# A change to a kernel

A Trainium2 kernel in Tile for eight cores. Each change is traced through the code before it is run; then its result is given, and at the end why.

## The inputs

From the reference program:

~~~python
D_MODEL = 1024
BATCH = 1
SEQ = 2048
DEPTH = 1
D_MIX = 2 * D_MODEL
D_SSD = D_MIX // 2
SSD_HEAD_DIM = 64
SSD_HEADS = D_SSD // SSD_HEAD_DIM
SSD_GROUPS = 2
HEADS_PER_GROUP = SSD_HEADS // SSD_GROUPS
D_STATE = 128
SSD_CONV = 4
CHUNK = 128
D_XBC = D_SSD + 2 * SSD_GROUPS * D_STATE
D_CF = D_MIX - D_SSD
CF_KERNEL = 31
D_FF = 4 * D_MODEL
D_IN_PROJ = D_SSD + D_XBC + SSD_HEADS + 2 * D_CF
EPS = 1e-5
kernel_name = "hymba_style_ssd_conformer_hybrid"
_first_inputs = setup_float32
_narrow_inputs = setup_float32
~~~

The reference program's inputs, by name, type and shape, before any split over the cores:

~~~text
x: bfloat16 [1, 2048, 1024]
c: bfloat16 [1, 1024]
w_ada: bfloat16 [1, 1024, 6144]
b_ada: bfloat16 [1, 6144]
norm_mix_w: bfloat16 [1, 1024]
w_in: bfloat16 [1, 1024, 4624]
conv_ssd_w: bfloat16 [1, 4, 1536]
conv_ssd_b: bfloat16 [1, 1536]
dt_bias: bfloat16 [1, 16]
a_log: bfloat16 [1, 16]
d_skip: bfloat16 [1, 16]
ssd_norm_w: bfloat16 [1, 1024]
conv_cf_w: bfloat16 [1, 31, 1024]
conv_cf_b: bfloat16 [1, 1024]
cf_ln_w: bfloat16 [1, 1024]
cf_ln_b: bfloat16 [1, 1024]
w_out: bfloat16 [1, 2048, 1024]
norm_mlp_w: bfloat16 [1, 1024]
w_mlp1: bfloat16 [1, 1024, 4096]
w_mlp2: bfloat16 [1, 4096, 1024]
norm_final_w: bfloat16 [1024]
~~~

## The kernel

This version passes the check below. Parts that the changes do not touch are left out, as marked.

~~~python
import contextlib
import random
import concourse.bass as bass
import concourse.tile as tile
from concourse import mybir
from concourse.kernels.custom_comms.operand import get_peer_info
from concourse.libnrt import ArmIdentity
F32 = mybir.dt.float32
BF = mybir.dt.bfloat16
AF = mybir.ActivationFunctionType
OP = mybir.AluOpType
AX = mybir.AxisListType
P = 128
D = 1024
KB = 8
T = 256
HALO = 32
TE = T + HALO
SEQ = 2048
DFF = 4096
NH = 16
EPS = 1e-5
GROUPS = [list(range(8))]
C_Z, C_XBC, C_DT, C_A, C_B, C_END = 0, 1024, 2560, 2576, 3600, 4624
def input_shard_spec():
    ax = ("core_a", "core_b", "hbm")
    return {
        "w_ada": (None, ax, None),
        "c": (None, ax),
    }
class Arena:
    def __init__(self, pool, limit):
        self.pool, self.limit, self.specs, self.off = pool, limit, {}, {}
    def want(self, name, shape, dtype, t0, t1, at=None):
        n = 1
        for s in shape[1:]:
            n *= s
        size = (n * mybir.dt.size(dtype) + 31) // 32 * 32
        self.specs[name] = (shape, dtype, t0, t1, size, at)
    def pack(self):
        fixed = [(n, v) for n, v in self.specs.items() if v[5] is not None]
        free = [(n, v) for n, v in self.specs.items() if v[5] is None]
        rng = random.Random(1)
        best = None
        for trial in range(400):
            if trial == 0:
                keys = {n: -v[4] for n, v in free}
            elif trial == 1:
                keys = {n: -v[4] * (v[3] - v[2] + 1) for n, v in free}
            else:
                keys = {n: -v[4] * (v[3] - v[2] + 20) ** rng.choice((0, 0.5, 1)) * rng.uniform(0.4, 1) for n, v in free}
            placed, offs, peak = [], {}, 0
            for name, (_, _, t0, t1, size, at) in fixed + sorted(free, key=lambda kv: keys[kv[0]]):
                off = at
                if off is None:
                    off = 0
                    for o, s, a, b in sorted(placed):
# ... lines 58 to 64 left out
                peak = max(peak, off + size)
            if best is None or peak < best[0]:
                best = (peak, offs)
        assert best[0] <= self.limit, (best[0], self.limit)
        self.off = best[1]
    def __call__(self, name):
        shape, dtype, _, _, _, _ = self.specs[name]
        return self.pool.tile(list(shape), dtype, name=name, tag=name, offset=self.off[name])
def kernel(tc, ins, outs):
    nc = tc.nc
    out = outs[0]
    x, w_in = ins["x"], ins["w_in"]
    V, S, G, PE, SY = nc.vector, nc.scalar, nc.gpsimd, nc.tensor, nc.sync
    with (
        tc.tile_pool(name="big", bufs=1) as big,
        tc.psum_pool(name="pmm", bufs=4) as pmm,
        tc.psum_pool(name="pr", bufs=2) as pr,
        tc.psum_pool(name="pt", bufs=2) as pt,
        tc.tile_pool(name="dram", bufs=1, space=bass.MemoryType.DRAM) as dram,
        contextlib.ExitStack() as stack,
    ):
        stack.enter_context(tc.manual_schedule(engines={mybir.EngineType.SP, mybir.EngineType.Pool, mybir.EngineType.DVE,
                                                       mybir.EngineType.Activation, mybir.EngineType.PE}))
        A = Arena(big, 207 * 1024)
        W = A.want
        W("wxbc", [P, KB, 1552], BF, 0, 39, at=0)
        W("wglu", [P, KB, 2048], BF, 0, 69, at=24832)
        W("wz", [P, KB, 1024], BF, 0, 84, at=24832 + 32768)
        for i in range(8):
            W(f"w1_{i}", [P, KB, 512], BF, 45 if i < 3 else 70 if i < 7 else 85, 139, at=i * 8192)
        W("wo0", [P, 8, 1024], BF, 0, 119, at=74240)
        W("wo1", [P, 8, 1024], BF, 0, 119, at=74240 + 16384)
        for i in range(4):
            W(f"w2_{i}", [P, 4, 1024], BF, 120, 159, at=74240 + i * 8192)
        for i in range(4, 8):
            W(f"w2_{i}", [P, 4, 1024], BF, 105, 159)
        W("identb", [P, P], BF, 0, 200)
        W("identf", [P, P], F32, 0, 200)
        W("onesb", [P, 4], BF, 0, 200)
        W("params", [P, 108], F32, 0, 200)
        W("scw", [P, 48], F32, 0, 13)
        W("hdb", [16, 2], BF, 0, 10)
        W("dskipb", [P, 8], BF, 0, 24)
        W("cin", [P, 1], BF, 0, 5)
        W("warm", [P, 1], F32, 0, 5)
        W("mod", [P, 48], F32, 0, 200)
        W("amix", [P, 8], F32, 0, 200)
        W("amlp", [P, 8], F32, 0, 200)
        W("gmix", [P, D], BF, 70, 130)
        W("gmlp", [P, D], BF, 70, 200)
        W("wf", [P, D], BF, 70, 200)
        W("xt", [P, 2, D], BF, 0, 16)
        W("xr", [P, 2, D], BF, 85, 130)
        W("x2", [P, 2, D], F32, 110, 200)
        W("mhalf", [P, 8], F32, 0, 200)
        W("smallf", [P, 64], F32, 0, 200)
        W("halom", [P, 8], F32, 0, 12)
        W("dskip", [P, 8], F32, 0, 74)
        W("hd", [16, 4], F32, 0, 18)
        W("prow", [56, P], BF, 0, 5)
        W("prowb", [52, P], BF, 0, 24)
        W("prow2", [48, P], BF, 0, 12)
        W("ca", [P, 8], F32, 0, 5)
        W("cab", [P, 2], BF, 0, 30)
        W("wada0", [P, 2048], BF, 0, 8)
        W("wada1", [P, 4096], BF, 0, 24)
        W("mp0", [P, 16], F32, 0, 10)
        W("mp1", [P, 32], F32, 0, 24)
        W("ms0", [16, P], F32, 0, 10)
        W("ms1", [16, 2, P], F32, 0, 24)
        W("mr0", [P, P], F32, 0, 10)
        W("mr1", [P, 2, P], F32, 0, 74)
        W("xh", [HALO, D], BF, 0, 10)
        W("sqj", [P, D], BF, 0, 10)
        W("xs", [P, 2, D], BF, 0, 10)
        W("xsh", [HALO, D], BF, 0, 10)
        W("hT", [P, KB, TE], BF, 10, 84)
        W("dtv", [16, T], F32, 12, 24)
        W("la", [16, T], F32, 12, 24)
        W("acs", [16, T], F32, 12, 24)
        W("wst", [16, T], F32, 12, 24)
        W("onesr", [16, T], F32, 0, 24)
        W("acs3", [80, T], BF, 0, 62)
        W("midb", [16, T], BF, 12, 24)
        W("dgd", [16, 16], F32, 12, 24)
        W("acsr", [16, T], F32, 12, 24)
        W("selc", [80, 16], BF, 0, 62)
        W("tokp", [P, 6, 16], F32, 12, 62)
        W("E", [P, NH, 384], BF, 33, 74)
        for i in range(2):
            W(f"seg{i}", [P, 2, 2, P], F32, 33, 62)
        W("EA", [P, NH, T], BF, 33, 90)
        W("Dt", [P, NH], F32, 12, 30)
        W("dgx", [P, 48, P], BF, 0, 24)
        W("xbT", [P, 12, 260], BF, 15, 24)
        W("xbS", [P, 12, T], BF, 15, 74)
        W("cbm", [P, 2, 384], BF, 25, 74)
        W("trim", [P, P], BF, 0, 30)
        W("btok", [P, 2, 2, P], BF, 25, 30)
        W("xdt", [P, 2, D], BF, 25, 74)
        W("xw", [P, 2, D], BF, 25, 30)
        W("pay", [P, 8, 132], BF, 25, 30)
        W("rcv", [P, 8, 132], BF, 25, 50)
        W("hs", [P, 8, P], F32, 33, 50)
        W("pre", [P, 8, P], BF, 33, 60)
        W("hin", [P, 8, P], BF, 33, 90)
        W("y1", [P, KB, T], BF, 33, 90)
        for i in range(2):
            W(f"th{i}", [P, TE], F32, 33, 69)
        W("uT", [P, KB, TE], BF, 33, 74)
        W("U4", [P, 32, 284], BF, 33, 74)
        W("ccr", [32, D], BF, 0, 18)
        W("sel16", [P, 16], F32, 0, 74)
        W("gmb", [P, 48], BF, 0, 74)
        W("cw", [P, 256], F32, 0, 62)
        W("m32", [P, 32], BF, 0, 62)
        W("cfw", [P, 256, 32], BF, 0, 74)
        W("sz", [P, KB, T], BF, 70, 90)
# ... lines 183 to 206 left out
        W("x2b2", [P, 256], F32, 121, 200)
        for i, n in enumerate((512, 256, 256)):
            W(f"mo1{i}", [P, n], F32, 140, 200)
            W(f"ob1{i}", [P, n], BF, 140, 200)
# ... lines 211 to 214 left out
        def ps(pool, shape, dtype=F32):
            tag = {id(pmm): "mm", id(pr): "r", id(pt): "t"}[id(pool)]
            tp_n[0] += 1
            return pool.tile(list(shape), dtype, tag=tag, name=f"{tag}{tp_n[0]}")
        SYNC = mybir.DependencyInfo(mybir.DependencyClass.Sync, mybir.DependencyReason.DATA)
        bulk_q = []
        def bulk(dst, src):
            ins_ = SY.dma_start(out=dst, in_=src)
            if len(bulk_q) >= 3:
                tc.add_manual_dep(ins_.ins, bulk_q[-3].ins.name, SYNC, reason="paced load")
            bulk_q.append(ins_)
            return ins_
        identf = A("identf")
        G.memset(identf[:], 0.0)
        G.affine_select(out=identf[:], in_=identf[:], compare_op=OP.not_equal, fill=1.0,
                        base=0, pattern=[[-1, P]], channel_multiplier=1)
        identb = A("identb")
        V.tensor_copy(identb[:], identf[:])
        smallf = A("smallf")
        V.memset(smallf[:, 0:4], 1.0)
        halom = A("halom")
        G.memset(halom[:], 1.0)
        G.memset(halom[:, 0:1], 0.0)
        mhalf = A("mhalf")
        G.memset(mhalf[:], -0.5)
        onesb = A("onesb")
        for j, v in enumerate((1.0, 1.0 / 512, 1.0 / D)):
            G.memset(onesb[:, j:j + 1], v)
        onesr = A("onesr")
# ... lines 244 to 251 left out
        sel16 = A("sel16")
        V.tensor_reduce(out=sel16[:], in_=identf[:].rearrange("p (r q) -> p q r", q=16), axis=AX.X, op=OP.add)
        trim = A("trim")
        G.memset(trim[:], 1.0)
        G.affine_select(out=trim[:], in_=trim[:], compare_op=OP.is_ge, fill=0.0,
                        base=0, pattern=[[1, P]], channel_multiplier=-1)
# ... lines 258 to 262 left out
        ca, cin = A("ca"), A("cin")
        SY.dma_start(out=cin[:], in_=ins["c"].rearrange("o k -> k o"), allow_slow_non_contiguous=True)
        pid_s = nc.sync.partition_id()
        pid_v = nc.vector.partition_id()
        wada0, wada1 = A("wada0"), A("wada1")
        S.dma_start(out=wada0[:], in_=ins["w_ada"][0, :, 0:2048])
        prow, prowb, prow2 = A("prow"), A("prowb"), A("prow2")
        r0 = 0
        PO = {}
        prm = []
        for nm, cnt in (("b_ada", 48), ("norm_mix_w", 8), ("norm_mlp_w", 8), ("conv_ssd_b", 12),
                        ("ssd_norm_w", 8), ("conv_cf_b", 8), ("cf_ln_w", 8), ("cf_ln_b", 8)):
            prm.append((nm, r0, cnt))
            PO[nm] = r0
            r0 += cnt
        def load_prm(eng, lst):
            for nm, r, cnt in lst:
                dst = prow[r:r + cnt, :] if r < 56 else prowb[r - 56:r - 56 + cnt, :]
                eng.dma_start(out=dst, in_=ins[nm][0, :].rearrange("(b p) -> b p", p=P))
        warm = A("warm")
        V.memset(warm[:], 0.0)
        S.activation(out=warm[:], in_=warm[:], func=AF.Exp)
        S.activation(out=ca[:, 0:1], in_=cin[:], func=AF.Tanh, scale=0.5)
        xt = A("xt")
        xh = A("xh")
        for t in range(2):
            SY.dma_start(out=xt[:, t, :], in_=x[0, bass.ds(pid_s * T + t * P, P), :])
        SY.dma_start(out=xh[:], in_=x[0, bass.ds((pid_s * T + (SEQ - HALO)) % SEQ, HALO), :])
        ccr = A("ccr")
        V.memset(ccr[0:1, :], 0.0)
        wxbc, wglu, wz = A("wxbc"), A("wglu"), A("wz")
        w3 = w_in[0].rearrange("(kb p) c -> p kb c", p=P)
        SY.dma_start(out=wxbc[:, :, 1536:1552], in_=w3[:, :, C_DT:C_A])
        hd, hdb = A("hd"), A("hdb")
        load_prm(SY, prm[0:2])
        SY.dma_start(out=prow2[:], in_=ins["conv_ssd_w"][0].rearrange("k (b p) -> (k b) p", p=P))
        V.tensor_scalar(out=ca[:, 1:2], in0=ca[:, 0:1], scalar1=0.5, scalar2=0.5, op0=OP.mult, op1=OP.add)
        cab = A("cab")
        V.tensor_tensor(out=cab[:, 0:1], in0=ca[:, 1:2], in1=cin[:], op=OP.mult)
        params = A("params")
        scw = A("scw")
        mod = A("mod")
        def warm_pe(n, cols, pool=pmm):
            pw = ps(pool, [P, 512])
            for _ in range(n):
                PE.matmul(pw[:, 0:cols], lhsT=wada0[:, 0:P], rhs=wada0[:, 0:cols], start=True, stop=True)
        def mod_partial(wt, nblk, mp, ms, between):
            pm = ps(pt, [P, nblk])
            for j in range(nblk):
                PE.matmul(pm[:, j:j + 1], lhsT=wt[:, j * P:(j + 1) * P], rhs=cab[:, 0:1], start=True, stop=True)
            V.tensor_copy(mp[:], pm[:])
            between()
            nh = nblk // 16
            pm2 = ps(pt, [16, nh, P])
            for i in range(nh):
                PE.transpose(pm2[:, i, :], mp[:, i * 16:(i + 1) * 16], identf[:])
            msv = ms[:] if nh == 2 else ms[:].unsqueeze(1)
            return V.tensor_copy(msv, pm2[:])
        @contextlib.contextmanager
        def exchange(dst):
            with tc.collective(replica_groups=GROUPS, shared_outs=[dst], sems=1) as cc:
                def send(src, **kw):
                    inc = cc.remote_dma_broadcast_einops(dst, src, remote_sem=cc.sems[0], **kw)
                    cc.wait_inc(cc.sems[0], inc, acquire=[dst])
                yield send
        def mod_finish(nblk, mr, lo):
            pm3 = ps(pt, [P, nblk])
            for i in range(nblk // 16):
                src = mr[:, i, :] if nblk == 32 else mr[:]
                PE.matmul(pm3[:, i * 16:(i + 1) * 16], lhsT=src, rhs=sel16[:], start=True, stop=True)
            V.tensor_tensor(out=mod[:, lo:lo + nblk], in0=pm3[:], in1=params[:, lo:lo + nblk], op=OP.add)
        mp0, ms0, mr0 = A("mp0"), A("ms0"), A("mr0")
        with exchange(mr0[:]) as send:
            pm = ps(pt, [P, 16])
            for j in range(16):
                PE.matmul(pm[:, j:j + 1], lhsT=wada0[:, j * P:(j + 1) * P], rhs=cab[:, 0:1], start=True, stop=True)
            S.copy(mp0[:], pm[:])
            warm_pe(1, 512)
            pm2 = ps(pt, [16, P])
            PE.transpose(pm2[:], mp0[:], identf[:])
            ms_copy = S.copy(ms0[:], pm2[:])
            warm_pe(1, 512)
            send(ms0[:], repeat="R p f -> S (R p) f")
        first = bulk(wxbc[:, :, 1024:1280], w3[:, :, C_XBC + 1024:C_XBC + 1280])
        tc.add_manual_dep(first.ins, ms_copy.ins.name, SYNC, reason="behind the first exchange")
        bulk(wxbc[:, :, 1280:1536], w3[:, :, C_XBC + 1280:C_XBC + 1536])
        load_prm(SY, prm[3:4])
        for j, nm in enumerate(("dt_bias", "a_log")):
            SY.dma_start(out=hdb[:, j:j + 1], in_=ins[nm][0, :].rearrange("(h o) -> h o", o=1),
                         allow_slow_non_contiguous=True)
        SY.dma_start(out=ccr[1:32, :], in_=ins["conv_cf_w"][0])
        load_prm(SY, prm[2:3] + prm[4:8])
        for q in range(4):
            bulk(wxbc[:, :, q * 256:(q + 1) * 256], w3[:, :, C_XBC + q * 256:C_XBC + (q + 1) * 256])
        for q in range(2):
            bulk(wada1[:, q * 2048:(q + 1) * 2048], ins["w_ada"][0, :, 2048 + q * 2048:4096 + q * 2048])
        dskip, dskipb = A("dskip"), A("dskipb")
        for hh in range(2):
            SY.dma_start(
                out=dskipb[hh * 64:(hh + 1) * 64, :],
                in_=ins["d_skip"][0, :].rearrange("(b h) -> h b", h=2)[hh:hh + 1, :].broadcast_to([64, 8]),
                allow_slow_non_contiguous=True)
        for q in range(4):
            for b, c0 in ((1, C_B), (0, C_A)):
                bulk(wglu[:, :, b * D + q * 256:b * D + (q + 1) * 256], w3[:, :, c0 + q * 256:c0 + (q + 1) * 256])
        for q in range(4):
            bulk(wz[:, :, q * 256:(q + 1) * 256], w3[:, :, q * 256:(q + 1) * 256])
        wo = [A("wo0"), A("wo1")]
        wov = ins["w_out"][0].rearrange("(kb p) c -> p kb c", p=P)
        def load_wo(i):
            for q in range(4):
                bulk(wo[i][:, 2 * q:2 * q + 2, :], wov[:, 8 * i + 2 * q:8 * i + 2 * q + 2, :])
        for q in (1, 0):
            load_wo(q)
        xs, xsh = A("xs"), A("xsh")
        sqj = A("sqj")
        ss = smallf
        def rstd_cols(dst, src, n, p=P):
            V.tensor_scalar(out=dst, in0=src, scalar1=EPS, scalar2=None, op0=OP.add)
            G.tensor_tensor(out=dst, in0=dst, in1=mhalf[0:p, 0:n], op=OP.pow)
        def rstd_sum(dst, a, b):
            V.scalar_tensor_tensor(out=dst, in0=a, scalar=EPS, in1=b, op0=OP.add, op1=OP.add)
            G.tensor_tensor(out=dst, in0=dst, in1=mhalf[:, 0:1], op=OP.pow)
        V.scalar_tensor_tensor(out=sqj[:], in0=xt[:, 0, :], scalar=1.0 / D, in1=xt[:, 0, :], op0=OP.mult, op1=OP.mult,
                               accum_out=ss[:, 0:1])
        S.activation(out=xs[:, 1, :], in_=xt[:, 1, :], func=AF.Square, scale=1.0 / 32, accum_out=ss[:, 1:2])
        rstd_cols(ss[:, 4:5], ss[:, 0:1], 1)
        V.scalar_tensor_tensor(out=sqj[0:HALO, 0:512], in0=xh[:, 0:512], scalar=1.0 / D, in1=xh[:, 0:512],
                               op0=OP.mult, op1=OP.mult, accum_out=ss[0:HALO, 2:3])
        S.activation(out=xsh[:, 512:D], in_=xh[:, 512:D], func=AF.Square, scale=1.0 / 32, accum_out=ss[0:HALO, 3:4])
        G.tensor_scalar(out=ss[:, 5:6], in0=ss[:, 1:2], scalar1=EPS, scalar2=None, op0=OP.add)
        G.tensor_tensor(out=ss[:, 5:6], in0=ss[:, 5:6], in1=mhalf[:, 0:1], op=OP.pow)
        V.tensor_scalar(out=xs[:, 0, :], in0=xt[:, 0, :], scalar1=ss[:, 4:5], scalar2=None, op0=OP.mult)
        V.scalar_tensor_tensor(out=ss[0:HALO, 6:7], in0=ss[0:HALO, 2:3], scalar=EPS, in1=ss[0:HALO, 3:4],
                               op0=OP.add, op1=OP.add)
        G.tensor_tensor(out=ss[0:HALO, 6:7], in0=ss[0:HALO, 6:7], in1=mhalf[0:HALO, 0:1], op=OP.pow)
        V.tensor_scalar(out=xs[:, 1, :], in0=xt[:, 1, :], scalar1=ss[:, 5:6], scalar2=None, op0=OP.mult)
        warm_pe(1, 512)
        pp = ps(pr, [P, 56], BF)
        PE.transpose(pp[:], prow[:], identb[0:56, 0:56])
        V.tensor_copy(params[:, 0:56], pp[:])
        pp2 = ps(pr, [P, 48], BF)
        PE.transpose(pp2[:], prow2[:], identb[0:48, 0:48])
        V.tensor_copy(scw[:], pp2[:])
        dgx = A("dgx")
        def dgx_build(eng, i):
            eng.tensor_tensor(out=dgx[:, 4 * i:4 * i + 4, :], in0=identb[:].unsqueeze(1).broadcast_to([P, 4, P]),
                              in1=scw[:, 4 * i:4 * i + 4].unsqueeze(2).broadcast_to([P, 4, P]), op=OP.mult)
        for i in (2, 5, 8, 11, 0, 3, 6, 9, 1, 4, 7, 10):
            dgx_build(G, i)
        warm_pe(6, 128)
        pxs = [ps(pmm, [P, 2, TE], BF) for _ in range(4)]
        def x_cols(k, t):
            cs = slice(k * P, (k + 1) * P)
            if t < 0:
                PE.transpose(pxs[k // 2][:, k % 2, 0:HALO], xsh[:, cs], identb[0:HALO, 0:HALO])
            else:
                PE.transpose(pxs[k // 2][:, k % 2, HALO + t * P:HALO + (t + 1) * P], xs[:, t, cs], identb[:])
        for k in range(KB):
            x_cols(k, 0)
        V.tensor_scalar(out=xsh[:, 0:512], in0=xh[:, 0:512], scalar1=ss[0:HALO, 6:7], scalar2=None, op0=OP.mult)
        S.activation(out=xsh[:, 512:D], in_=xh[:, 512:D], func=AF.Copy, scale=ss[0:HALO, 6:7])
        for k in range(KB):
            x_cols(k, 1)
        mod_finish(16, mr0, 0)
        for k in range(KB):
            x_cols(k, -1)
        warm_pe(5, 256, pr)
        amix, amlp = A("amix"), A("amlp")
        V.scalar_tensor_tensor(out=amix[:], in0=mod[:, 8:16], scalar=1.0,
                               in1=params[:, PO["norm_mix_w"]:PO["norm_mix_w"] + 8], op0=OP.add, op1=OP.mult)
        hT = A("hT")
        for k in range(KB):
            src = pxs[k // 2][:, k % 2, :]
            if k in (2, 3, 6):
                S.activation(out=hT[:, k, :], in_=src, func=AF.Identity, scale=amix[:, k:k + 1], bias=mod[:, k:k + 1])
            else:
                V.tensor_scalar(out=hT[:, k, :], in0=src, scalar1=amix[:, k:k + 1], scalar2=mod[:, k:k + 1],
                                op0=OP.mult, op1=OP.add)
        V.tensor_scalar(out=hT[:, :, 0:HALO], in0=hT[:, :, 0:HALO], scalar1=halom[:, bass.ds(pid_v, 1)],
                        scalar2=None, op0=OP.mult)
        V.tensor_copy(hd[:, 0:2], hdb[:])
        S.activation(out=hd[:, 2:3], in_=hd[:, 1:2], func=AF.Exp)
        pdt = ps(pt, [16, T])
        for k in range(KB):
            PE.matmul(pdt[:], lhsT=wxbc[:, k, 1536:1552], rhs=hT[:, k, HALO:TE], start=(k == 0), stop=(k == KB - 1))
        dtv, la, acs, wst = (A(n) for n in ("dtv", "la", "acs", "wst"))
        S.activation(out=dtv[:], in_=pdt[:], func=AF.Softplus, bias=hd[:, 0:1])
        V.tensor_scalar(out=la[:], in0=dtv[:], scalar1=hd[:, 2:3], scalar2=-1.0, op0=OP.mult, op1=OP.mult)
        V.tensor_tensor_scan(out=acs[:], data0=onesr[:], data1=la[:], initial=0.0, op0=OP.mult, op1=OP.add)
        acsr, mid = A("acsr"), A("midb")
        Dt, dgd = A("Dt"), A("dgd")
        S.activation(out=wst[:], in_=acs[:], func=AF.Exp, scale=-1.0, bias=acs[:, T - 1:T])
        V.tensor_scalar(out=dgd[:], in0=identf[0:16, 0:16], scalar1=acs[:, T - 1:T], scalar2=None, op0=OP.mult)
        V.tensor_copy(acs3[0:16, :], acs[:])
        V.tensor_tensor(out=acsr[:], in0=acs[:], in1=acs3[0:16, :], op=OP.subtract)
        V.tensor_tensor(out=wst[:], in0=wst[:], in1=dtv[:], op=OP.mult)
        V.tensor_copy(acs3[32:48, :], acsr[:])
        V.tensor_copy(mid[:], acsr[:])
        V.tensor_tensor(out=acs3[64:80, :], in0=acsr[:], in1=mid[:], op=OP.subtract)
        pid_a = nc.scalar.partition_id()
        xbT, xbS = A("xbT"), A("xbS")
        cb0 = PO["conv_ssd_b"]
        tokp = A("tokp")
        def xbc_proj(m):
            pa = ps(pmm, [P, 260])
            for k in range(KB):
                PE.matmul(pa[:], lhsT=wxbc[:, k, m * P:(m + 1) * P], rhs=hT[:, k, 28:TE],
                          start=(k == 0), stop=(k == KB - 1))
            if m % 2:
                S.copy(xbT[:, m, :], pa[:])
            else:
                V.tensor_copy(xbT[:, m, :], pa[:])
        def xbc_conv(m):
            pc = ps(pr, [P, T])
            for k in range(4):
                PE.matmul(pc[:], lhsT=dgx[:, k * 12 + m, :], rhs=xbT[:, m, 1 + k:1 + k + T],
                          start=(k == 0), stop=(k == 3))
            S.activation(out=xbS[:, m, :], in_=pc[:], func=AF.Silu, bias=params[:, cb0 + m:cb0 + m + 1])
        def dt_rows():
            pD = ps(pt, [P, 16])
            PE.matmul(pD[:], lhsT=onesr[:, 0:P], rhs=dgd[:], start=True, stop=True)
            S.activation(out=Dt[:], in_=pD[:], func=AF.Exp)
            ptk = ps(pr, [P, 6, 16])
            for j, src in enumerate((acs, dtv, wst)):
                for t in range(2):
                    PE.transpose(ptk[:, 2 * j + t, :], src[:, t * P:(t + 1) * P], identf[0:16, 0:16])
            V.tensor_scalar(out=tokp[:, 0:2, :], in0=ptk[:, 0:2, :], scalar1=-1.0, scalar2=None, op0=OP.mult)
            V.tensor_copy(tokp[:, 2:6, :], ptk[:, 2:6, :])
        cw = A("cw")
        pcw = ps(pt, [P, 8, 32], BF)
        for b in range(8):
            PE.transpose(pcw[:, b, :], ccr[:, b * P:(b + 1) * P], identb[0:32, 0:32])
        cwq = cw[:].rearrange("p (b q g) -> p b q g", q=4, g=8)
        def cw_copies():
            for s in range(4):
                for q in range(4):
                    V.tensor_copy(cwq[32 * s:32 * s + 32, :, q, :],
                                  pcw[32 * q:32 * q + 32].rearrange("p b (g s) -> p b g s", s=4)[:, :, :, s])
        cfw = A("cfw")
        def cfw_build(lo, hi):
            for h in range(lo, hi):
                G.tensor_tensor(out=cfw[:, h * 16:(h + 1) * 16, :],
                                in0=m32[:].unsqueeze(1).broadcast_to([P, 16, 32]),
                                in1=cw[:, h * 16:(h + 1) * 16].unsqueeze(2).broadcast_to([P, 16, 32]), op=OP.mult)
        xorder = [8, 9, 10, 11] + list(range(8))
        for n_, m in enumerate(xorder):
            xbc_proj(m)
            if n_ == 7:
                cw_copies()
            if n_ == 3:
                dt_rows()
                pp3 = ps(pr, [P, 52], BF)
                PE.transpose(pp3[:], prowb[:], identb[0:52, 0:52])
                V.tensor_copy(params[:, 56:108], pp3[:])
            if n_ >= 4:
                xbc_conv(xorder[n_ - 4])
        mp1, ms1, mr1 = A("mp1"), A("ms1"), A("mr1")
        with exchange(mr1[:]) as send:
            cfw_build(0, 8)
            mod_partial(wada1, 32, mp1, ms1, lambda: xbc_conv(xorder[8]))
            send(ms1[:], repeat="R p h f -> S (R p) h f")
        for m in xorder[9:]:
            xbc_conv(m)
        V.tensor_copy(dskip[:], dskipb[:])
        cbm = A("cbm")
        btok = A("btok")
        pbt = ps(pt, [P, 4, P], BF)
        for g in range(2):
            for t in range(2):
                PE.transpose(pbt[:, 2 * g + t, :], xbS[:, 8 + g, t * P:(t + 1) * P], identb[:])
        V.tensor_copy(btok[:].rearrange("p g t n -> p (g t) n"), pbt[:])
        xdt, xw = A("xdt"), A("xw")
# ... lines 536 to 538 left out
        for t in range(2):
            pxt = ps(pmm, [P, D], BF)
            for b in range(8):
                PE.transpose(pxt[:, b * P:(b + 1) * P], xbS[:, b, t * P:(t + 1) * P], identb[:])
            pxts.append(pxt)
        def xscaled(dst, t, j):
            V.tensor_tensor(out=dst[:, t, :].rearrange("p (h d) -> p h d", d=64),
                            in0=pxts[t][:].rearrange("p (h d) -> p h d", d=64),
                            in1=tokp[:, j + t, :].unsqueeze(2).broadcast_to([P, 16, 64]), op=OP.mult)
        for t in range(2):
            xscaled(xw, t, 4)
        E, EA = A("E"), A("EA")
        segs = [A("seg0"), A("seg1")]
        y1 = A("y1")
        def e_rows(hp):
            pR = ps(pr, [P, 2, T])
            for j in range(2):
                h = 2 * hp + j
                PE.matmul(pR[:, j, :], lhsT=selc[:, h:h + 1].broadcast_to([80, P]), rhs=acs3[:], start=True, stop=True)
            sg = segs[hp % 2]
            for j in range(2):
                h = 2 * hp + j
                for t in range(2):
                    V.tensor_scalar(out=sg[:, j, t, :], in0=pR[:, j, t * P:(t + 1) * P],
                                    scalar1=tokp[:, t, h:h + 1], scalar2=0.0, op0=OP.add, op1=OP.min)
            return pR
        def e_exps(hp, pR):
            S.activation(out=EA[:, 2 * hp:2 * hp + 2, :], in_=pR[:], func=AF.Exp)
            for j in range(2):
                h = 2 * hp + j
                S.activation(out=E[:, h, P:T], in_=pR[:, j, P:T], func=AF.Exp, bias=tokp[:, 0, h:h + 1])
            S.activation(out=E[:, 2 * hp:2 * hp + 2, :].rearrange("p h (b l) -> p h b l", l=P)[:, :, 0:3:2, :],
                         in_=segs[hp % 2][:], func=AF.Exp)
        def y_weights(hp):
            g = hp // 4
            V.tensor_tensor(out=E[:, 2 * hp:2 * hp + 2, :], in0=E[:, 2 * hp:2 * hp + 2, :],
                            in1=cbm[:, g:g + 1, :].broadcast_to([P, 2, 384]), op=OP.mult)
        def y_diag(hp):
            py = ps(pt, [P, T])
            for j in range(2):
                h = 2 * hp + j
                rows = slice(64 * j, 64 * j + 64)
                PE.matmul(py[rows, :], lhsT=xdt[:, 0, h * 64:(h + 1) * 64], rhs=E[:, h, 0:T],
                          start=True, stop=False)
                PE.matmul(py[rows, P:T], lhsT=xdt[:, 1, h * 64:(h + 1) * 64], rhs=E[:, h, T:384],
                          start=False, stop=True)
            V.scalar_tensor_tensor(out=y1[:, hp, :], in0=xbS[:, hp, :], scalar=dskip[:, hp:hp + 1],
                                   in1=py[:], op0=OP.mult, op1=OP.add)
        uT = A("uT")
        ths = [A("th0"), A("th1")]
        U4 = A("U4")
        w1 = {}
        w1v = ins["w_mlp1"][0].rearrange("(kb p) c -> p kb c", p=P)
        ud = [dram.tile([n * P, TE], BF, name=f"ud{b}") for b, n in enumerate((4, 2, 2))]
        def load_w1(idx):
            for i in idx:
                w1[i] = A(f"w1_{i}")
                for h in range(2):
                    bulk(w1[i][:, 4 * h:4 * h + 4, :], w1v[:, 4 * h:4 * h + 4, i * 512:(i + 1) * 512])
        def u4_batch(b, lo, hi):
            SY.dma_start(out=ud[b][:].rearrange("(i p) n -> p i n", p=P), in_=uT[:, lo:hi, :])
            src = ud[b][:].rearrange("(g c) n -> c g n", c=32)
            for s in range(4):
                SY.dma_start(out=U4[32 * s:32 * s + 32, 4 * lo:4 * hi, :], in_=src[:, :, s + 1:s + 285])
        def ssd_scan():
            pre, hs, hin = A("pre"), A("hs"), A("hin")
# ... lines 605 to 607 left out
            for j in range(1, 7):
                for hh in range(2):
                    cs = slice(hh * 64, hh * 64 + 64)
                    V.scalar_tensor_tensor(out=hs[:, j + 1, cs], in0=hs[:, j, cs], scalar=dec[:, j, hh:hh + 1],
                                           in1=rcv[:, j, cs], op0=OP.mult, op1=OP.add)
                G.tensor_copy(pre[:, j, :], hs[:, j, :])
            G.tensor_copy(pre[:, 7, :], hs[:, 7, :])
            with exchange(hin[:]) as send:
                send(pre[:], rearrange="R p S f -> S p R f")
            return hin
        def glu_mm(i):
            pa = ps(pmm, [P, TE])
            pb = ps(pmm, [P, TE])
            for k in range(KB):
                PE.matmul(pb[:], lhsT=wglu[:, k, D + i * P:D + (i + 1) * P], rhs=hT[:, k, :],
                          start=(k == 0), stop=(k == KB - 1))
            for k in range(KB):
                PE.matmul(pa[:], lhsT=wglu[:, k, i * P:(i + 1) * P], rhs=hT[:, k, :],
                          start=(k == 0), stop=(k == KB - 1))
            return pa, pb
        for t in range(2):
            xscaled(xdt, t, 2)
# ... lines 630 to 632 left out
        with exchange(rcv[:]) as send:
            cfw_build(8, 10)
            for g in range(2):
                pS = ps(pr if g else pt, [P, 512])
                for t in range(2):
                    PE.matmul(pS[:], lhsT=btok[:, g, t, :], rhs=xw[:, t, g * 512:(g + 1) * 512],
# ... lines 639 to 642 left out
        for g in range(2):
            pcb = ps(pt, [P, 384])
            Bt, Ct = xbS[:, 8 + g, :], xbS[:, 10 + g, :]
            PE.matmul(pcb[:, 0:T], lhsT=Bt[:, 0:P], rhs=Ct[:], start=True, stop=True)
            PE.matmul(pcb[:, T:384], lhsT=Bt[:, P:T], rhs=Ct[:, P:T], start=True, stop=True)
            V.tensor_tensor(out=cbm[:, g, 0:P], in0=pcb[:, 0:P], in1=trim[:], op=OP.mult)
            V.tensor_copy(cbm[:, g, P:T], pcb[:, P:T])
            V.tensor_tensor(out=cbm[:, g, T:384], in0=pcb[:, T:384], in1=trim[:], op=OP.mult)
        e_exps(0, pR)
        for i in range(8):
            if i:
                pab = glu_mm(i)
            pa, pb = pab
            th = ths[i % 2]
            S.activation(out=th[:], in_=pb[:], func=AF.Tanh, scale=0.5)
            if i < 7:
                pR = e_rows(i + 1)
            V.scalar_tensor_tensor(out=uT[:, i, :], in0=th[:], scalar=1.0, in1=pa[:], op0=OP.add, op1=OP.mult)
            if i < 7:
                e_exps(i + 1, pR)
# ... lines 663 to 672 left out
            if i == 1:
                mod_finish(32, mr1, 16)
                V.scalar_tensor_tensor(out=amlp[:], in0=mod[:, 32:40], scalar=1.0,
                                       in1=params[:, PO["norm_mlp_w"]:PO["norm_mlp_w"] + 8], op0=OP.add, op1=OP.mult)
                V.tensor_copy(gmb[:], mod[:])
            if i >= 2:
                y_diag(i - 2)
        for hp in range(8):
            g = hp // 4
            G.tensor_tensor(out=EA[:, 2 * hp:2 * hp + 2, :], in0=EA[:, 2 * hp:2 * hp + 2, :],
                            in1=xbS[:, 10 + g:11 + g, :].broadcast_to([P, 2, T]), op=OP.mult)
        load_w1(range(3, 7))
        gmix, gmlp, wf = A("gmix"), A("gmlp"), A("wf")
        def gate_row(j):
            dst, col = ((gmix, 16), (gmlp, 40))[j // 2]
            half = j % 2
            pg = ps(pr, [P, 512])
            for b in range(4):
                bb = half * 4 + b
                PE.matmul(pg[:, b * P:(b + 1) * P],
                          lhsT=gmb[:, col + bb:col + bb + 1].broadcast_to([P, P]), rhs=identb[:],
                          start=True, stop=True)
            S.copy(dst[:, half * 512:(half + 1) * 512], pg[:])
        sz, uu = A("sz"), A("uu")
        ccb = PO["conv_cf_b"]
        def z_block(i):
            pz = ps(pmm, [P, T])
            for k in range(KB):
                PE.matmul(pz[:], lhsT=wz[:, k, i * P:(i + 1) * P], rhs=hT[:, k, HALO:TE],
                          start=(k == 0), stop=(k == KB - 1))
            S.activation(out=sz[:, i, :], in_=pz[:], func=AF.Silu)
        def cf_block(i):
            pc = ps(pmm, [P, T])
            for g in range(8):
                for q in range(4):
                    PE.matmul(pc[32 * q:32 * q + 32, :], lhsT=cfw[:, (i * 4 + q) * 8 + g, :],
                              rhs=U4[:, i * 4 + q, 4 * g:4 * g + T], start=(g == 0), stop=(g == 7))
            S.activation(out=uu[:, i, 0, :], in_=pc[:], func=AF.Identity, bias=params[:, ccb + i:ccb + i + 1])
            V.tensor_tensor(out=uu[:, i, 1, :], in0=uu[:, i, 0, :], in1=uu[:, i, 0, :], op=OP.mult)
# ... lines 712 to 714 left out
        def y_off(hp):
            py = ps(pr, [P, T])
            for j in range(2):
                h = 2 * hp + j
                PE.matmul(py[64 * j:64 * j + 64, :], lhsT=hin[:, hp, 64 * j:64 * j + 64], rhs=EA[:, h, :],
                          start=True, stop=True)
            V.tensor_tensor(out=y1[:, hp, :], in0=y1[:, hp, :], in1=py[:], op=OP.add)
            G.tensor_tensor(out=yg[:, hp, :], in0=y1[:, hp, :], in1=sz[:, hp, :], op=OP.mult)
        def y_square(hp):
            V.tensor_tensor(out=ysq[:, hp:hp + 4, :], in0=yg[:, hp:hp + 4, :], in1=yg[:, hp:hp + 4, :], op=OP.mult)
        def y_stats(g):
            pyc = ps(pt, [P, 2])
            for t in range(2):
                for i in range(4):
                    PE.matmul(pyc[:, t:t + 1], lhsT=ysq[:, 4 * g + i, t * P:(t + 1) * P],
                              rhs=onesb[:, 1:2], start=(i == 0), stop=(i == 3))
            c0 = 4 * g
            V.tensor_scalar(out=yc[:, c0:c0 + 2], in0=pyc[:], scalar1=EPS, scalar2=None, op0=OP.add)
            G.tensor_tensor(out=yc[:, c0 + 2:c0 + 4], in0=yc[:, c0:c0 + 2], in1=mhalf[:, 0:2], op=OP.pow)
        def y_out(g):
            c0 = 4 * g
            pyb = ps(pt, [P, T])
            for t in range(2):
                PE.matmul(pyb[:, t * P:(t + 1) * P], lhsT=yc[:, c0 + 2 + t:c0 + 3 + t].broadcast_to([P, P]),
                          rhs=identf[:], start=True, stop=True)
            S.copy(rstdy[:, g, :], pyb[:])
            for i in range(4 * g, 4 * g + 4):
                V.scalar_tensor_tensor(out=yo[:, i, :], in0=yg[:, i, :], scalar=params[:, sn + i:sn + i + 1],
                                       in1=rstdy[:, g, :], op0=OP.mult, op1=OP.mult)
# ... lines 744 to 747 left out
        def u_stats():
            pst = ps(pt, [P, 4])
            for t in range(2):
                for j in range(2):
                    for i in range(8):
                        PE.matmul(pst[:, 2 * j + t:2 * j + t + 1], lhsT=uu[:, i, j, t * P:(t + 1) * P],
                                  rhs=onesb[:, 2:3], start=(i == 0), stop=(i == 7))
            V.tensor_copy(uc[:, 0:4], pst[:])
            V.tensor_tensor(out=uc[:, 4:6], in0=uc[:, 0:2], in1=uc[:, 0:2], op=OP.mult)
            V.tensor_tensor(out=uc[:, 6:8], in0=uc[:, 2:4], in1=uc[:, 4:6], op=OP.subtract)
            V.tensor_scalar(out=uc[:, 6:8], in0=uc[:, 6:8], scalar1=0.0, scalar2=EPS, op0=OP.max, op1=OP.add)
            G.tensor_tensor(out=uc[:, 8:10], in0=uc[:, 6:8], in1=mhalf[:, 0:2], op=OP.pow)
        def u_rows():
            pbc = ps(pt, [P, 2, T])
            for j in range(2):
                for t in range(2):
                    c0 = 8 * j + t
                    PE.matmul(pbc[:, j, t * P:(t + 1) * P], lhsT=uc[:, c0:c0 + 1].broadcast_to([P, P]), rhs=identf[:],
                              start=True, stop=True)
            V.tensor_copy(mean[:], pbc[:, 0, :])
            S.copy(rstdu[:], pbc[:, 1, :])
        def u_out(i):
            V.tensor_tensor(out=ut[:, i:i + 2, :], in0=uu[:, i:i + 2, 0, :],
                            in1=mean[:].unsqueeze(1).broadcast_to([P, 2, T]), op=OP.subtract)
            V.tensor_tensor(out=ut[:, i:i + 2, :], in0=ut[:, i:i + 2, :],
                            in1=rstdu[:].unsqueeze(1).broadcast_to([P, 2, T]), op=OP.mult)
            for j in (i, i + 1):
                S.activation(out=uo[:, j, :], in_=ut[:, j, :], func=AF.Silu, scale=params[:, lw + j:lw + j + 1],
                             bias=params[:, lb + j:lb + j + 1])
# ... lines 777 to 783 left out
        SY.dma_start(out=wf[:], in_=ins["norm_final_w"].rearrange("(o d) -> o d", o=1).broadcast_to([P, D]))
# ... lines 785 to 809 left out
        def wout(t, n, half, lo=0, hi=8):
            src = uo if half else yo
            for kb in range(lo, hi):
                PE.matmul(acc[t, n][:], lhsT=src[:, kb, t * P:(t + 1) * P],
                          rhs=wo[half][:, kb, n * 512:(n + 1) * 512], start=(half == 1 and kb == 0),
                          stop=(half == 0 and kb == 7))
# ... lines 816 to 829 left out
        def load_w2(idx):
            for i in idx:
                w2[i] = A(f"w2_{i}")
                for h in range(2):
                    bulk(w2[i][:, 2 * h:2 * h + 2, :], w2v[:, i * 4 + 2 * h:i * 4 + 2 * h + 2, :])
# ... lines 835 to 837 left out
        FS = 12
        def mlp1(f, ts):
            pf = ps(pmm, [P, ts.stop - ts.start])
            for k in range(KB):
                PE.matmul(pf[:], lhsT=w1[f // 4][:, k, (f % 4) * P:(f % 4 + 1) * P], rhs=h2T[:, k, ts],
                          start=(k == 0), stop=(k == KB - 1))
            S.activation(out=hr[:, f % 4, ts], in_=pf[:], func=AF.Relu)
            V.tensor_tensor(out=hff[:, f, ts], in0=hr[:, f % 4, ts], in1=hr[:, f % 4, ts], op=OP.mult)
        def x2_add(t, n):
            cs = slice(n * 512, (n + 1) * 512)
            V.tensor_tensor(out=x2[:, t, cs], in0=acc[t, n][:], in1=gmix[:, cs], op=OP.mult)
            V.tensor_tensor(out=x2[:, t, cs], in0=x2[:, t, cs], in1=xr[:, t, cs], op=OP.add)
        def x2_sq(t, n):
            cs = slice(n * 512, (n + 1) * 512)
            S.activation(out=sqj2[:, cs], in_=x2[:, t, cs], func=AF.Square, scale=1.0 / 32,
                         accum_out=ss[:, 24 + 2 * t + n:25 + 2 * t + n])
        def x2_norm(t):
            rstd_sum(ss[:, 10 + t:11 + t], ss[:, 24 + 2 * t:25 + 2 * t], ss[:, 25 + 2 * t:26 + 2 * t])
            V.tensor_scalar(out=xs2[:, t, :], in0=x2[:, t, :], scalar1=ss[:, 10 + t:11 + t], scalar2=None, op0=OP.mult)
# ... lines 857 to 918 left out
        cc.wait_entry_barrier(synchronizes=[oall0[:], *(o[:] for o in oal1)])
        def deliver(sem, src, dst, engines, store):
            for arm in tc.SwitchCoreId([mybir.EngineType.Pool, *engines], n=512):
                chip = [ArmIdentity(k, n=512) for k in range(arm - arm % 8, arm - arm % 8 + 8)]
# ... lines 923 to 932 left out
        def mm_half(n):
            a2 = ps(pmm, [P, 512])
            cs = slice(n * 512, (n + 1) * 512)
            for k in range(32):
                PE.matmul(a2[:], lhsT=hff[:, k, 0:P], rhs=w2[k // 4][:, k % 4, cs],
                          start=(k == 0), stop=(k == 31))
            return a2
        def add_half(n, a2):
            cs = slice(n * 512, (n + 1) * 512)
            V.tensor_tensor(out=mo[:, cs], in0=a2[:], in1=gmlp[:, cs], op=OP.mult)
            V.tensor_tensor(out=mo[:, cs], in0=mo[:, cs], in1=x2[:, 0, cs], op=OP.add)
            S.activation(out=sqj2[:, cs], in_=mo[:, cs], func=AF.Square, scale=1.0 / 32, accum_out=ss[:, 16 + n:17 + n])
        def mm_part(u, k0, k1, a3):
            t0, nt, nq = pieces[u]
            nc_ = D // nq
            for k in range(k0, k1):
                for q in range(nq):
                    PE.matmul(a3[nt * q:nt * q + nt, :], lhsT=hff[:, k, P + t0:P + t0 + nt],
                              rhs=w2[k // 4][:, k % 4, nc_ * q:nc_ * q + nc_], start=(k == 0), stop=(k == 31))
        def add_part(u, a3):
            nq = pieces[u][2]
            V.tensor_tensor(out=mo1[u][:], in0=a3[:], in1=gmq[nq][:], op=OP.mult)
            V.tensor_tensor(out=mo1[u][:], in0=mo1[u][:], in1=x2b[u][:], op=OP.add)
            S.activation(out=sqj2[:, 0:D // nq], in_=mo1[u][:], func=AF.Square, scale=1.0 / 32,
                         accum_out=ss[:, 32 + u:33 + u])
        def sum_part(u):
            nq = pieces[u][2]
            pq = ps(pt, [P, 1])
            PE.matmul(pq[:], lhsT=swp[nq][:], rhs=ss[:, 32 + u:33 + u], start=True, stop=True)
            rstd_cols(ss[:, 36 + u:37 + u], pq[:], 1)
            V.scalar_tensor_tensor(out=ob1[u][:], in0=mo1[u][:], scalar=ss[:, 36 + u:37 + u], in1=wfq[nq][:],
                                   op0=OP.mult, op1=OP.mult)
        ov = out[0].rearrange("(r t p) d -> t p r d", t=2, p=P)
        ot = out[0].rearrange("(r t q) d -> t q r d", t=2, q=P)
        def store_p():
            SY.dma_start(out=ov[0, :, 0, :], in_=ob[:])
            for r0, r1 in ((0, 4), (4, 7)):
                SY.dma_start(out=ov[0, :, r0 + 1:r1 + 1, :], in_=oall0[:, r0:r1, :])
        def store_part(u):
            t0, nt, nq = pieces[u]
            nc_ = D // nq
            for own in (True, False):
                for q in range(nq):
                    e = S if u == 2 and q % 2 else SY
                    rs, cs = slice(nt * q, nt * q + nt), slice(nc_ * q, nc_ * q + nc_)
                    if own:
                        e.dma_start(out=ot[1, t0:t0 + nt, 0, cs], in_=ob1[u][rs, :])
                    else:
                        e.dma_start(out=ot[1, t0:t0 + nt, 1:8, cs], in_=oal1[u][rs, :, :])
        SP, ACT = mybir.EngineType.SP, mybir.EngineType.Activation
# ... lines 983 to 987 left out
        V.scalar_tensor_tensor(out=ob[:], in0=mo[:], scalar=ss[:, 22:23], in1=wf[:], op0=OP.mult, op1=OP.mult)
# ... lines 989 to 1001 left out
~~~

## The check

Each version is built for the chip and then run in the instruction-level simulator with its race detector on. The run must end, and the outputs must be finite and agree with the reference within bounds. A version can fail by a data race, a semaphore race, a deadlock, NaN or inf, wrong values, a read of memory that it has not written, or a refusal by the build. The simulator fills memory that was never written with NaN and refuses most reads of bytes that still belong to an earlier tile. Tile gives a tile its slot at its first write; tiles of one tag take their slots in the order in which the code first writes them, while other ready work may be reordered; a deadlock over slots is found when the kernel is built. The race detector takes semaphore waits and drains, with what follows from them, as order. Queue order serves between TensorE's matmuls and transposes, except in the row-tile case below; on another engine it does not order a compute instruction's write after an earlier compute instruction's read, whatever the distance. It also counts as data races, when nothing orders them, two engines on one PSUM bank and 32-partition quadrant, reads included; two matmuls from different row tiles of one tiling mode into one bank and quadrant; and two Pool instructions in which different Q7 cores both read or both write the same 16 partitions, the cores being counted from each operand's start partition. A wait on an engine's compute instruction covers its earlier compute instructions. Most reads of SBUF or PSUM bytes last written under another tensor's name are refused, padding included.

## Change 1, to the kernel above

~~~diff
--- before.py
+++ after.py
@@ -108,7 +108,6 @@
         W("cin", [P, 1], BF, 0, 5)
         W("warm", [P, 1], F32, 0, 5)
         W("mod", [P, 48], F32, 0, 200)
-        W("amix", [P, 8], F32, 0, 200)
         W("amlp", [P, 8], F32, 0, 200)
         W("gmix", [P, D], BF, 70, 130)
         W("gmlp", [P, D], BF, 70, 200)
@@ -155,7 +154,11 @@
             W(f"seg{i}", [P, 2, 2, P], F32, 33, 62)
         W("EA", [P, NH, T], BF, 33, 90)
         W("Dt", [P, NH], F32, 12, 30)
-        W("dgx", [P, 48, P], BF, 0, 24)
+        W("dgx", [P, 32, P], BF, 0, 24)
+        for i in range(2):
+            W(f"cva{i}", [P, T], F32, 15, 24)
+        W("hm", [P, 16], F32, 0, 12)
+        W("hhf", [P, 8, HALO], F32, 0, 14)
         W("xbT", [P, 12, 260], BF, 15, 24)
         W("xbS", [P, 12, T], BF, 15, 74)
         W("cbm", [P, 2, 384], BF, 25, 74)
@@ -343,17 +346,18 @@
             ms_copy = S.copy(ms0[:], pm2[:])
             warm_pe(1, 512)
             send(ms0[:], repeat="R p f -> S (R p) f")
+        for j, nm in enumerate(("dt_bias", "a_log")):
+            SY.dma_start(out=hdb[:, j:j + 1], in_=ins[nm][0, :].rearrange("(h o) -> h o", o=1),
+                         allow_slow_non_contiguous=True)
+        load_prm(SY, prm[2:4])
         first = bulk(wxbc[:, :, 1024:1280], w3[:, :, C_XBC + 1024:C_XBC + 1280])
         tc.add_manual_dep(first.ins, ms_copy.ins.name, SYNC, reason="behind the first exchange")
         bulk(wxbc[:, :, 1280:1536], w3[:, :, C_XBC + 1280:C_XBC + 1536])
-        load_prm(SY, prm[3:4])
-        for j, nm in enumerate(("dt_bias", "a_log")):
-            SY.dma_start(out=hdb[:, j:j + 1], in_=ins[nm][0, :].rearrange("(h o) -> h o", o=1),
-                         allow_slow_non_contiguous=True)
-        SY.dma_start(out=ccr[1:32, :], in_=ins["conv_cf_w"][0])
-        load_prm(SY, prm[2:3] + prm[4:8])
+        load_prm(SY, prm[4:8])
         for q in range(4):
             bulk(wxbc[:, :, q * 256:(q + 1) * 256], w3[:, :, C_XBC + q * 256:C_XBC + (q + 1) * 256])
+            if q == 1:
+                SY.dma_start(out=ccr[1:32, :], in_=ins["conv_cf_w"][0])
         for q in range(2):
             bulk(wada1[:, q * 2048:(q + 1) * 2048], ins["w_ada"][0, :, 2048 + q * 2048:4096 + q * 2048])
         dskip, dskipb = A("dskip"), A("dskipb")
@@ -405,19 +409,23 @@
         PE.transpose(pp2[:], prow2[:], identb[0:48, 0:48])
         V.tensor_copy(scw[:], pp2[:])
         dgx = A("dgx")
-        def dgx_build(eng, i):
-            eng.tensor_tensor(out=dgx[:, 4 * i:4 * i + 4, :], in0=identb[:].unsqueeze(1).broadcast_to([P, 4, P]),
-                              in1=scw[:, 4 * i:4 * i + 4].unsqueeze(2).broadcast_to([P, 4, P]), op=OP.mult)
-        for i in (2, 5, 8, 11, 0, 3, 6, 9, 1, 4, 7, 10):
-            dgx_build(G, i)
+        PEM = [8, 9, 10, 11, 0, 2, 4, 6]
+        scm = scw[:].rearrange("p (k m) -> p m k", m=12)
+        for i, m in enumerate(PEM):
+            G.tensor_tensor(out=dgx[:, 4 * i:4 * i + 4, :], in0=identb[:].unsqueeze(1).broadcast_to([P, 4, P]),
+                            in1=scm[:, m, :].unsqueeze(2).broadcast_to([P, 4, P]), op=OP.mult)
         warm_pe(6, 128)
-        pxs = [ps(pmm, [P, 2, TE], BF) for _ in range(4)]
+        KA, KV = (0, 1, 3, 6), (2, 4, 5, 7)
+        pxs = [ps(pmm, [P, 4, T], BF) for _ in range(2)]
+        pxh = ps(pr, [P, KB, HALO], BF)
+        def x_view(k):
+            return pxs[0][:, KA.index(k), :] if k in KA else pxs[1][:, KV.index(k), :]
         def x_cols(k, t):
             cs = slice(k * P, (k + 1) * P)
             if t < 0:
-                PE.transpose(pxs[k // 2][:, k % 2, 0:HALO], xsh[:, cs], identb[0:HALO, 0:HALO])
+                PE.transpose(pxh[:, k, :], xsh[:, cs], identb[0:HALO, 0:HALO])
             else:
-                PE.transpose(pxs[k // 2][:, k % 2, HALO + t * P:HALO + (t + 1) * P], xs[:, t, cs], identb[:])
+                PE.transpose(x_view(k)[:, t * P:(t + 1) * P], xs[:, t, cs], identb[:])
         for k in range(KB):
             x_cols(k, 0)
         V.tensor_scalar(out=xsh[:, 0:512], in0=xh[:, 0:512], scalar1=ss[0:HALO, 6:7], scalar2=None, op0=OP.mult)
@@ -428,24 +436,31 @@
         for k in range(KB):
             x_cols(k, -1)
         warm_pe(5, 256, pr)
-        amix, amlp = A("amix"), A("amlp")
-        V.scalar_tensor_tensor(out=amix[:], in0=mod[:, 8:16], scalar=1.0,
+        amlp, hm, hhf = A("amlp"), A("hm"), A("hhf")
+        V.scalar_tensor_tensor(out=mod[:, 8:16], in0=mod[:, 8:16], scalar=1.0,
                                in1=params[:, PO["norm_mix_w"]:PO["norm_mix_w"] + 8], op0=OP.add, op1=OP.mult)
+        V.tensor_scalar(out=hm[:], in0=mod[:, 0:16], scalar1=halom[:, bass.ds(pid_v, 1)], scalar2=None, op0=OP.mult)
         hT = A("hT")
-        for k in range(KB):
-            src = pxs[k // 2][:, k % 2, :]
-            if k in (2, 3, 6):
-                S.activation(out=hT[:, k, :], in_=src, func=AF.Identity, scale=amix[:, k:k + 1], bias=mod[:, k:k + 1])
-            else:
-                V.tensor_scalar(out=hT[:, k, :], in0=src, scalar1=amix[:, k:k + 1], scalar2=mod[:, k:k + 1],
-                                op0=OP.mult, op1=OP.add)
-        V.tensor_scalar(out=hT[:, :, 0:HALO], in0=hT[:, :, 0:HALO], scalar1=halom[:, bass.ds(pid_v, 1)],
-                        scalar2=None, op0=OP.mult)
+        for j, (op, c0) in enumerate(((OP.mult, 8), (OP.add, 0))):
+            V.tensor_tensor(out=hT[:, :, 0:HALO] if j else hhf[:], in0=hhf[:] if j else pxh[:],
+                            in1=hm[:, c0:c0 + 8].unsqueeze(2).broadcast_to([P, KB, HALO]), op=op)
+        for k in KA:
+            S.activation(out=hT[:, k, HALO:TE], in_=x_view(k), func=AF.Identity, scale=mod[:, 8 + k:9 + k],
+                         bias=mod[:, k:k + 1])
+        for k in KV:
+            V.tensor_scalar(out=hT[:, k, HALO:TE], in0=x_view(k), scalar1=mod[:, 8 + k:9 + k], scalar2=mod[:, k:k + 1],
+                            op0=OP.mult, op1=OP.add)
         V.tensor_copy(hd[:, 0:2], hdb[:])
         S.activation(out=hd[:, 2:3], in_=hd[:, 1:2], func=AF.Exp)
         pdt = ps(pt, [16, T])
+        xorder = [8, 9, 10, 11] + list(range(8))
+        pa2 = [ps(pmm, [P, 260]) for _ in range(2)]
         for k in range(KB):
-            PE.matmul(pdt[:], lhsT=wxbc[:, k, 1536:1552], rhs=hT[:, k, HALO:TE], start=(k == 0), stop=(k == KB - 1))
+            fl = dict(start=(k == 0), stop=(k == KB - 1))
+            PE.matmul(pdt[:], lhsT=wxbc[:, k, 1536:1552], rhs=hT[:, k, HALO:TE], **fl)
+            for j in range(2):
+                m = xorder[j]
+                PE.matmul(pa2[j][:], lhsT=wxbc[:, k, m * P:(m + 1) * P], rhs=hT[:, k, 28:TE], **fl)
         dtv, la, acs, wst = (A(n) for n in ("dtv", "la", "acs", "wst"))
         S.activation(out=dtv[:], in_=pdt[:], func=AF.Softplus, bias=hd[:, 0:1])
         V.tensor_scalar(out=la[:], in0=dtv[:], scalar1=hd[:, 2:3], scalar2=-1.0, op0=OP.mult, op1=OP.mult)
@@ -464,19 +479,30 @@
         xbT, xbS = A("xbT"), A("xbS")
         cb0 = PO["conv_ssd_b"]
         tokp = A("tokp")
-        def xbc_proj(m):
-            pa = ps(pmm, [P, 260])
-            for k in range(KB):
-                PE.matmul(pa[:], lhsT=wxbc[:, k, m * P:(m + 1) * P], rhs=hT[:, k, 28:TE],
-                          start=(k == 0), stop=(k == KB - 1))
-            if m % 2:
+        cva = [A("cva0"), A("cva1")]
+        def xbc_proj(m, pa=None):
+            if pa is None:
+                pa = ps(pmm, [P, 260])
+                for k in range(KB):
+                    PE.matmul(pa[:], lhsT=wxbc[:, k, m * P:(m + 1) * P], rhs=hT[:, k, 28:TE],
+                              start=(k == 0), stop=(k == KB - 1))
+            if m not in PEM:
+                cv = cva[m // 2 % 2]
+                V.tensor_scalar(out=cv[:], in0=pa[:, 1:1 + T], scalar1=scw[:, m:m + 1], scalar2=None, op0=OP.mult)
+                for k in range(1, 4):
+                    V.scalar_tensor_tensor(out=cv[:], in0=pa[:, 1 + k:1 + k + T], scalar=scw[:, k * 12 + m:k * 12 + m + 1],
+                                           in1=cv[:], op0=OP.mult, op1=OP.add)
+                S.activation(out=xbS[:, m, :], in_=cv[:], func=AF.Silu, bias=params[:, cb0 + m:cb0 + m + 1])
+            elif m % 2:
                 S.copy(xbT[:, m, :], pa[:])
             else:
                 V.tensor_copy(xbT[:, m, :], pa[:])
         def xbc_conv(m):
+            if m not in PEM:
+                return
             pc = ps(pr, [P, T])
             for k in range(4):
-                PE.matmul(pc[:], lhsT=dgx[:, k * 12 + m, :], rhs=xbT[:, m, 1 + k:1 + k + T],
+                PE.matmul(pc[:], lhsT=dgx[:, PEM.index(m) * 4 + k, :], rhs=xbT[:, m, 1 + k:1 + k + T],
                           start=(k == 0), stop=(k == 3))
             S.activation(out=xbS[:, m, :], in_=pc[:], func=AF.Silu, bias=params[:, cb0 + m:cb0 + m + 1])
         def dt_rows():
@@ -505,9 +531,8 @@
                 G.tensor_tensor(out=cfw[:, h * 16:(h + 1) * 16, :],
                                 in0=m32[:].unsqueeze(1).broadcast_to([P, 16, 32]),
                                 in1=cw[:, h * 16:(h + 1) * 16].unsqueeze(2).broadcast_to([P, 16, 32]), op=OP.mult)
-        xorder = [8, 9, 10, 11] + list(range(8))
         for n_, m in enumerate(xorder):
-            xbc_proj(m)
+            xbc_proj(m, pa2[n_] if n_ < 2 else None)
             if n_ == 7:
                 cw_copies()
             if n_ == 3:
~~~

### Trace

1. Hunks in order.
 - `amix` goes; `mod[:, 8:16]` takes its place.
 - `dgx` shrinks from 48 to 32 blocks. `cva0`, `cva1`, `hm` and `hhf` are new.
 - On SP, the `hdb`, `prowb` and `ccr` loads move.
 - `dgx` is built for the eight `PEM` blocks only.
 - `pxs` becomes two full banks of tag "mm", and `pxh` is new in tag "r".
 - `hT` is written as a halo part and a body part.
 - `pa2` (two "mm" tiles) is accumulated beside `pdt`.
 - `xbc_proj` runs the convolution on V for m = 1, 3, 5, 7; `xorder` moves up.

2. Does anything still need `amix` or the old `mod[:, 8:16]`? The printed readers of `mod` are the halo and body lines, `amlp` (cols 32:40) and `gmb`, whose used columns are 16 to 23 and 40 to 47. `mod_finish(32, mr1, 16)` writes 16:48 and leaves 8:16 alone. The update reads and writes the same V elements in place. This closes.

3. Space. `dgx` gives back 4096 bytes over 0..24. The additions are 2048 (15..24), 1024 (0..14) and 64 (0..12), so the early sum falls. The fullest printed time is about 45, above byte 107008: U4 18176, cfw 16384, E 12288, EA 8192, xbS 6144, uT and hT 9216, segs 4096, xdt, hs and y1 12288, hin and pre 4096, th 2304, rcv 2112, cbm 1536. That is 96832, and with about 5000 of small tiles near 101800 against 104960. No printed addition lives at that time. However, the list length changes the draws from `rng`, so the 400 packings differ from before. The complete total cannot be formed, because some wants are left out.

4. Are the declared lifetimes true? `hm` is written after `mod_finish(16, ...)` and last read by the two halo lines, before the `dtv` family (from 12). `hhf` ends there too, before `xbT` (15). `cva` is first written at n_ = 5, after `xbT` at n_ = 0, and last read by S at n_ = 11. Those fit.

5. `scw` is still `W("scw", [P, 48], F32, 0, 13)`. Its old readers were only the `dgx` builds. New readers are `scalar1=scw[:, m:m + 1]` and `scalar=scw[:, k * 12 + m:...]` at n_ = 5, 7, 9, 11. Their declared time is that of `cva`, 15 to 24. Could another tile take its bytes meanwhile? The packer may lay `scw` under any tile starting after 13. Among printed wants those first written before n_ = 11 are `xbT`, `xbS` and `cva0/1`, all from 15. Tiles from 25 on (`cbm`, `btok`, `xw`) are written after the loop, so sharing with them is harmless.

6. If `scw` lies under `xbT`, the copy `V.tensor_copy(xbT[:, m, :], pa[:])` for m = 8 would need `scw` released, while the release needs V instructions queued behind it: a cycle. Under `cva0`, the first `tensor_scalar` would wait on its own read. So the stale 13 is a genuine hazard, but it bites only if the placement does that.

7. How probable is that placement? `scw` is 192 bytes and mostly goes late, lowest offset first. The hole 73984..74240 between `wz` and `wo0` is 256 bytes; in a size-ordered trial of the printed wants alone `identb` fills it. Then come holes below U4, E and EA, all from 33 and so harmless. In that trial `wada1` and `dgx` lie under U4 and leave 1792 bytes. `xbT` (6240) goes under E, where `wada0` (4096) and a 2048-byte tile cover 6144 of it early, leaving 96 bytes, too few for `scw`. The winning trial is unknown and lines of the packer are left out, so the hazard stays possible and unproved.

8. SP moves. `prm[2:4]` covers `prowb` rows 0 to 19 and `prm[4:8]` the rest, so all 52 rows are written before `pp3`. `ccr` rows 1 to 31 load after q = 1, and row 0 comes from the memset. `pcw` on PE waits for that load. The paced loads wait on earlier loads and on `ms_copy`, which lies before them. No load waits for `pcw`, so there is no circle.

9. `dgx`: `scm[:, m, :]` picks columns m, 12+m, 24+m and 36+m. For m = 8 it fills blocks 0..3, for m = 0 blocks 16..19, for m = 6 blocks 28..31. `xbc_conv` reads `PEM.index(m) * 4 + k`: equal. G operands are SBUF.

10. PSUM. A `pxs` tile is 4·256·2 = 2048 bytes, one bank; `pxh` is 512. Transposes write even runs at 4-byte starts and nothing accumulates there. The Trainium skill's PSUM page says each such element lands at its own address. S reads only the KA bank and V only the KV bank, after the transposes that Tile's dependencies put first. Tag "r" goes `pp`, `pp2`, `pxh`, warm tile: `pxh` needs the `params` copy and the warm tile the `scw` copy, both earlier. In tag "mm", after `pxs` and `pa2`, the projection at n_ = 2 takes the slot of `pxs[0]`, whose S readers precede the matmuls that consumed `hT`.

11. Are three interleaved groups safe? `pdt`, `pa2[0]` and `pa2[1]` are separate tiles, hence separate banks, and each starts at k = 0 only. The skill's PSUM page limits the clearing of `has_written` to the output's bank, so nothing is lost. Weight columns 1024:1280 come from `first`.

12. Halo values: (x·scale)·mask + shift·mask equals the old (x·scale+shift)·mask. `hhf` is written whole before its read; one PSUM input only. The body covers k = 0..7 through KA and KV, so every `hT` byte read from column 28 has a writer.

13. V convolution, m = 1: taps read `pa[:, 1 + k:257 + k]`, at most column 259 of 260. `cva` indices for 1, 3, 5, 7 are 0, 1, 0, 1; Tile orders the m = 5 overwrite after the S read. The bias is written at n_ = 3, before n_ = 5. `xbc_conv` returns for 1, 3, 5, 7 and their `xbS` rows come from S instead. m = 9 and 11 are in `PEM` and still take the S copy. `xorder[8]` is 4, still convolved inside the second exchange. `xbT` rows 1, 3, 5, 7 are unread.

14. Weighing. Arithmetic, banks and loads close. The riskiest new access is the late read of `scw` past its declared 13; it would be a deadlock at build if the packer gave its bytes to `xbT`, `xbS` or a `cva`. Printed lines only make that possible, and early tiles tend to fill those bytes. The new packing draw is a smaller risk. A pass is the forecast, with deadlock next. The lines that would carry it are the `wada0` and `xs` wants covering the early bytes.

Verdict before the run: it passes the check (chance of passing: 58 in 100).

### Result

The version deadlocked.

~~~text
concourse.bass_interp.DeadlockException: Deadlock detected!
Tile xbS_421 (needed by I-488, InstActivation from kernel.py::507) is waiting for a slot of tag 'xbS' (without tag= or offset=, a tile's tag is its name) of pool 'big' (bufs=1); live tiles on the bytes of that tag's free slots: scw_199.
Tile r28_519 (needed by I-520, InstMatmult from kernel.py::505) is waiting for a slot of tag 'r' of pool 'pr' (bufs=2); all of that tag's slots are held by r24_483, r26_503.
If the tiles on a line above must be live at the same time, raise bufs= for their tag or give some of them another tag.
If tiles on the same bytes must be live at the same time, give one of them other bytes, for example with offset= or a larger ring window.
Core 0, ins I-502, InstActivation from kernel.py::495 deadlocked waiting for instruction I-488, InstActivation from kernel.py::507 to start in instruction I-502
Core 0, ins I-508, InstActivation from kernel.py::507 deadlocked waiting for instruction I-502, InstActivation from kernel.py::495 to start in instruction I-508
Core 0, ins I-521, InstMatmult from kernel.py::505 deadlocked waiting for instruction I-520, InstMatmult from kernel.py::505 to start in instruction I-521
Core 0, ins I-522, InstMatmult from kernel.py::505 deadlocked waiting for instruction I-521, InstMatmult from kernel.py::505 to start in instruction I-522
Core 0, ins I-524, InstActivation from kernel.py::507 deadlocked waiting for instruction I-523, InstMatmult from kernel.py::505 to complete in instruction I-524
Core 0, ins I-524, InstActivation from kernel.py::507 deadlocked waiting for instruction I-508, InstActivation from kernel.py::507 to start in instruction I-524
Core 0, ins I-526, InstMatmult from kernel.py::487 deadlocked waiting for instruction I-523, InstMatmult from kernel.py::505 to start in instruction I-526
Core 0, ins I-527, InstMatmult from kernel.py::487 deadlocked waiting for instruction I-526, InstMatmult from kernel.py::487 to start in instruction I-527
[cut]
~~~

## Trying a fix

Step 5 found this fault and step 6 the kind of cycle. The packer laid scw_199 (declared 0 to 13) under xbS_421. I-488 at line 507 waits for its release, while the later scw readers on V sit behind matmuls I-521 to I-527, blocked because r24 and r26 stay held. The declaration must reach 24, like cva.

~~~diff
--- before.py
+++ after.py
@@ -103,5 +103,5 @@
         W("onesb", [P, 4], BF, 0, 200)
         W("params", [P, 108], F32, 0, 200)
-        W("scw", [P, 48], F32, 0, 13)
+        W("scw", [P, 48], F32, 0, 24)
         W("hdb", [16, 2], BF, 0, 10)
         W("dskipb", [P, 8], BF, 0, 24)
~~~

With 24 as its end, scw overlaps xbT, xbS and both cva tiles in time, so the packer must keep their bytes apart; tiles from 25 on are written after its last read. The r tiles then drain as before. It costs 192 bytes over 14 to 24, when less is live than at 45. The order of rng draws stays, but the placement can move and expose another too-short lifetime, or a later race the deadlock hid. Chance of passing: 85 in 100.

The patched version passed the check.

The run confirms the longer interval and shows no second fault that the deadlock hid; the patched version was not run on a chip. This cures the fault and keeps the whole change, giving up only the reuse of 192 bytes. "matmuls I-521 to I-527" is false, since I-524 is an InstActivation. "must reach 24" is too strong: a shorter end that overlaps the wants from 15 would do as well. No other printed lifetime had to be changed for the version to pass.

## Why change 1 failed

The rule comes from the message and the manual schedule: a tile gets its slot at its first write, once the tiles on its bytes are released, while each engine keeps code order. `Arena` lets wants with disjoint declared intervals share bytes, so a declared end before the last reader can close a circle. Before the change only the `dgx` builds on G read `scw`, and none of them waited for `xbS`.

On a chip. The build stops while the instructions are being ordered, so no program exists and nothing reaches a chip.

The trace in hindsight. Step 5 found the false interval and listed `xbS`. Step 6 holds but stops short: it followed the circle for `xbT` and `cva0` only. The misjudgement is in steps 7 and 14. Step 7 guessed one size-ordered trial, fitted `xbT` alone and never placed `xbS`, though `pack` keeps the best of 400 trials. "Early tiles tend to fill those bytes" was assumed.

The printed code gives the check that mattered: reads at n_ = 5 to 11 against a declared end of 13, with `xbS` first written at n_ = 4. The exact placement rests partly on lines left out, so certainty was not available, but a false declaration on such a path deserved more than 42 percent.

Step 14 names `xs` as covering; `xs` is 2·1024·2 = 4096 bytes, while step 7 needed a 2048-byte tile. The second risk named, the packing draw over the longer list of wants, is also in the patched version, which passed.

To carry over. When a change adds a later reader of a tile placed by declared lifetimes, compare that read with the declared end, and follow every tile whose interval starts after that end and whose first write comes before the read in code order. If the placement puts such a tile on the same bytes, and the late read cannot run until that tile has been written, the build deadlocks. Declare the overlap instead of relying on the placement.
